# A change to a kernel

A Trainium2 kernel in Tile for eight cores. Each change is traced through the code before it is run; then its result is given, and at the end why.

## The inputs

From the reference program:

~~~python
D_MODEL = 1024
BATCH = 1
SEQ = 1024
DEPTH = 1
CHUNK = 64
POOL_WINDOWS = (2, 4, 8, 16)
POOL_GROUP = 64
D_POOL = POOL_GROUP * len(POOL_WINDOWS)
N_HEADS = 8
HEAD_DIM = 64
D_ATTN = N_HEADS * HEAD_DIM
N_PREV_CHUNKS = 8
BAND = (N_PREV_CHUNKS + 1) * CHUNK
REL_CLIP = 128
N_REL = 2 * REL_CLIP + 1
D_CONV = 256
CONV_WIDTH = 31
D_FF = 4 * D_MODEL
N_BRANCH = 3
IN_SIZES = (D_POOL, D_ATTN, D_ATTN, D_ATTN, 2 * D_CONV, N_BRANCH * D_MODEL)
IN_SPLITS = tuple(int(v) for v in np.cumsum(IN_SIZES)[:-1])
D_IN = int(sum(IN_SIZES))
ALPHA = (2.0 * DEPTH) ** 0.25
BETA = (8.0 * DEPTH) ** -0.25
LN_EPS = 1e-5
NEG_INF = -1e30
kernel_name = "hybrid_chunk_causal_pool_attn_conv_block"
_drawn_inputs = setup_float32
def setup_float32(seed: int = 0) -> dict:
    key = jax.random.key(0)
    ks = jax.random.split(key, 26)
    L, D = DEPTH, D_MODEL
    def nrm(k, shape, scale):
        return jax.random.normal(k, shape, jnp.float32) * scale
    return {
        'x': nrm(ks[0], (BATCH, SEQ, D), 1.0),
        'c': nrm(ks[1], (BATCH, D), 1.0),
        'w_ada': nrm(ks[2], (L, D, 6 * D), 0.5 * D ** -0.5),
        'b_ada': nrm(ks[3], (L, 6 * D), 0.02),
        'w_in': nrm(ks[4], (L, D, D_IN), D ** -0.5),
        'b_gate': nrm(ks[5], (L, N_BRANCH * D), 0.1),
        'w_pool': nrm(ks[6], (L, len(POOL_WINDOWS), POOL_GROUP, POOL_GROUP), POOL_GROUP ** -0.5),
        'pool_scale': 1.0 + nrm(ks[7], (L, D_POOL), 0.1),
        'rel_bias': nrm(ks[8], (L, N_HEADS, N_REL), 0.1),
        'conv_w': nrm(ks[9], (L, CONV_WIDTH, D_CONV), CONV_WIDTH ** -0.5),
        'conv_b': nrm(ks[10], (L, D_CONV), 0.02),
        'conv_ln_g': 1.0 + nrm(ks[11], (L, D_CONV), 0.05),
        'conv_ln_b': nrm(ks[12], (L, D_CONV), 0.02),
        'w_br_pool': nrm(ks[13], (L, D_POOL, D), BETA * D_POOL ** -0.5),
        'w_br_attn': nrm(ks[14], (L, D_ATTN, D), BETA * D_ATTN ** -0.5),
        'w_br_conv': nrm(ks[15], (L, D_CONV, D), BETA * D_CONV ** -0.5),
        'w_o': nrm(ks[16], (L, D, D), BETA * D ** -0.5),
        'ln_mix_g': 1.0 + nrm(ks[17], (L, D), 0.05),
        'ln_mix_b': nrm(ks[18], (L, D), 0.02),
        'w_ff1': nrm(ks[19], (L, D, D_FF), D ** -0.5),
        'b_ff1': nrm(ks[20], (L, D_FF), 0.02),
        'w_ff2': nrm(ks[21], (L, D_FF, D), BETA * D_FF ** -0.5),
        'b_ff2': nrm(ks[22], (L, D), 0.02),
        'ln_ff_g': 1.0 + nrm(ks[23], (L, D), 0.05),
        'ln_ff_b': nrm(ks[24], (L, D), 0.02),
    }
def setup_float32(seed=0):
    import zlib
    import numpy as np
    out = dict(_drawn_inputs(seed))
    spreads = {}
    factors = {'b_ada': 3.627,
     'b_gate': 8.0,
     'pool_scale': 8.0,
     'rel_bias': 31.624,
     'conv_b': 8.0,
     'conv_ln_g': 34.385,
     'conv_ln_b': 64.0,
     'w_br_attn': 3.407,
     'ln_mix_b': 2.924,
     'b_ff1': 8.0,
     'b_ff2': 8.0,
     'ln_ff_b': 2.849}
    for name, (base, spread) in spreads.items():
        noise = np.random.default_rng([zlib.crc32(name.encode()), seed]).standard_normal(out[name].shape)
        drawn = base * np.exp(spread * noise) if base else spread * noise
        out[name] = __import__('jax').numpy.asarray(drawn.astype(out[name].dtype))
    for name, factor in factors.items():
        out[name] = (out[name] * factor).astype(out[name].dtype)
    return out
def setup_inputs():
    return {k: jnp.asarray(v).astype(jnp.bfloat16) for k, v in setup_float32(0).items()}
~~~

## The kernel

This version passes the check below.

~~~python
from contextlib import ExitStack
import numpy as np
import concourse.bass as bass
from concourse import mybir
BF = mybir.dt.bfloat16
F32 = mybir.dt.float32
I32 = mybir.dt.int32
ALU = mybir.AluOpType
ACT = mybir.ActivationFunctionType
ALPHA = 2.0 ** 0.25
EPS = 1e-5
C8 = ("core_a", "core_b", "hbm")
KB = 1024
RSQ = (1.93119314, -1.36475455, 0.43356914)
def input_shard_spec():
    return {
        "c": (None, C8),
        "w_ada": (None, C8, None),
        "rel_bias": (None, C8, None),
        "w_br_pool": (None, None, C8),
        "w_br_attn": (None, None, C8),
        "w_br_conv": (None, None, C8),
    }
def kernel(tc, ins, outs):
    nc = tc.nc
    import ml_dtypes
    bf = ml_dtypes.bfloat16
    G = [list(range(8))]
    def sync_after(inst, dep):
        tc.add_manual_dep(inst.ins, dep.ins.name, mybir.DependencyInfo(mybir.DependencyClass.Sync, mybir.DependencyReason.DATA), reason="order of loads")
    cnt = np.zeros((8, 128, 2, 16), np.float32)
    for r in range(8):
        for tl in range(2):
            for p in range(128):
                w = (2, 4, 8, 16)[tl * 2 + p // 64]
                for t in range(16):
                    cnt[r, p, tl, t] = 1.0 / (min(t + 1, w) if r == 0 else w)
    msk = np.ones((8, 128, 1), np.float32)
    msk[0] = 0.0
    cnt = np.concatenate([cnt.reshape(8, 128, 32), msk], axis=2)
    idf = np.concatenate([np.eye(128), np.eye(128)[::-1]], axis=1).astype(bf)
    ident_d = nc.inline_tensor(idf, name="c_ident")
    cnt_d = nc.inline_tensor(cnt, name="c_cnt")
    w_in = ins["w_in"]
    with (
        tc.sbuf_pool(name="map", bufs=1) as mp,
        tc.sbuf_pool(name="sm", bufs=1) as sm,
        tc.sbuf_pool(name="wk", bufs=2) as wk,
        tc.psum_pool(name="ps2", bufs=2) as ps2,
        tc.psum_pool(name="ps1", bufs=4) as ps1,
        ExitStack() as es,
    ):
        def M(name, shape, off, dt=BF):
            return mp.tile(shape, dt, name=name, offset=int(off * KB))
        def pb2(shape, dt=F32):
            return ps2.tile(shape, dt, name="b2", tag="b2")
        def pb1(shape, dt=F32):
            return ps1.tile(shape, dt, name="b1", tag="b1")
        wf1 = [None] * 8
        wf2 = [None] * 8
        wada = M("wada", [128, 6144], 56)
        wcp = M("wcp", [128, 8, 768], 68)
        UTr = [M(f"UTr{i}", [128, 8, 4, 128], 80 + 8 * i) for i in range(2)]
        dgs = M("dgs", [128, 2, 31, 128], 96)
        qT = M("qT", [128, 1024], 112)
        kT = M("kT", [128, 1024], 114)
        V = M("V", [128, 8, 128], 116)
        B = M("B", [128, 640], 118, F32)
        snegs = [M(f"sneg{i}", [128, 640], 120.5 + 2.5 * i, F32) for i in range(2)]
        Ps = [M(f"P{i}", [128, 640], 125.5 + 1.25 * i) for i in range(2)]
        UTm = M("UTm", [128, 8, 1024], 128)
        wg = M("wg", [128, 8, 3, 128], 144)
        gt = [[M(f"gt{b}{n}", [128, 512], 150 + b + 3 * n) for n in range(2)] for b in range(3)]
        ms = [M(f"m{b}", [128, 512], 156 + b) for b in range(3)]
        x_sb = M("x_sb", [128, 1024], 128)
        xn = M("xn", [128, 1024], 130)
        xo = sm.tile([128, 1024], BF, name="xo")
        uTr = M("uTr", [128, 8, 128], 156)
        wqk = M("wqk", [128, 8, 128], 150)
        wv = M("wv", [128, 8, 64], 152)
        uw = M("uw", [128, 8, 160], 153)
        h2 = M("h2", [128, 2, 160], 176)
        sg = M("sg", [128, 2, 160], 176.625, F32)
        xp = M("xp", [128, 2, 160], 177.875, F32)
        s2 = M("s2", [128, 2, 160], 179.125, F32)
        s4 = M("s4", [128, 2, 160], 180.375, F32)
        s8 = M("s8", [128, 160], 181.625, F32)
        s16 = M("s16", [128, 160], 182.25, F32)
        pt = M("pt", [128, 2, 128], 182.875, F32)
        pp = M("pp", [128, 2, 128], 183.875)
        hc = M("hc", [128, 2, 128], 184.375)
        cn = M("cn", [128, 256], 184.875)
        st_ = M("st_", [128, 2, 128], 185.375, F32)
        sy = M("sy", [128, 2, 128], 186.375, F32)
        PCm = M("PCm", [128, 4, 128], 187.375)
        PTs = [M(f"PT{i}", [128, 640], 86 + 1.25 * i) for i in range(2)]
        wo = M("wo", [128, 8, 1024], 40)
        MAPEND = 188.375
        es.enter_context(tc.manual_schedule())
        pid = nc.sync.partition_id()
        pidp = nc.gpsimd.partition_id()
        c_sb = sm.tile([128, 1], BF, name="c_sb")
        nc.scalar.dma_start(out=c_sb[:], in_=ins["c"][0, :].rearrange("(p o) -> p o", o=1))
        idt = sm.tile([128, 256], BF, name="idt")
        nc.scalar.dma_start(out=idt[:], in_=ident_d[:, :])
        ident = idt[:, 0:128]
        flip = idt[:, 128:256]
        nc.sync.dma_start(out=x_sb[:], in_=ins["x"][0, bass.ds(pid * 128, 128), :])
        cw_sb = sm.tile([31, 256], BF, name="cw_sb")
        nc.scalar.dma_start(out=cw_sb[:], in_=ins["conv_w"][0, :, :])
        nc.scalar.dma_start(out=wada[:, 0:2048], in_=ins["w_ada"][0, :, 0:2048])
        rows1 = sm.tile([48, 128], BF, name="rows1")
        nc.scalar.dma_start(out=rows1[:], in_=ins["b_ada"][0, :].rearrange("(r p) -> r p", p=128))
        h = pid * 64
        for dst, off in ((wqk[:, :, 0:64], 256), (wqk[:, :, 64:128], 768), (wv[:], 1280)):
            nc.sync.dma_start(out=dst, in_=w_in[0, :, bass.ds(h + off, 64)].rearrange("(k p) c -> p k c", p=128))
        rb = ins["rel_bias"]
        ext = nc.dram_tensor("relext", [1, 512], BF)
        HK = sm.tile([128, 4, 128], BF, name="HK")
        tcol = sm.tile([128, 1], BF, name="tcol")
        def hank(t, off, sp, n=128):
            v = t[0:1, off:off + 1]
            return bass.AP(v.tensor, v.offset, [[sp, 128], [1, n]])
        rb2 = rb[0, :, :]
        nc.gpsimd.dma_start(out=ext[0:1, 0:257], in_=rb2)
        nc.gpsimd.dma_start(out=ext[0:1, 257:512].rearrange("o (j e) -> o j e", e=1), in_=bass.AP(rb2.tensor, rb2[0:1, 256:257].offset, [[257, 1], [0, 255], [1, 1]]))
        nc.gpsimd.dma_start(out=HK[:, 0, :], in_=hank(rb2, 1, 1))
        nc.gpsimd.dma_start(out=tcol[:], in_=hank(rb2, 256, 0, 1))
        mhalf = sm.tile([128, 1], F32, name="mhalf")
        nc.vector.memset(mhalf[:], -0.5)
        onesd = sm.tile([128, 128], BF, name="onesd")
        nc.vector.memset(onesd[:], 1.0 / 1024.0)
        nc.vector.memset(qT[64:128, :], 0.0)
        nc.vector.memset(kT[64:128, :], 0.0)
        nc.vector.memset(V[:, :, 64:128], 1.0)
        wpl = sm.tile([128, 2, 128], BF, name="wpl")
        nc.vector.memset(wpl[:], 0.0)
        cntt = sm.tile([128, 33], F32, name="cntt")
        nc.sync.dma_start(out=cntt[:], in_=cnt_d[bass.ds(pid, 1), :, :].rearrange("o p f -> (o p) f"))
        rows2 = sm.tile([8, 128], BF, name="rows2")
        for n, k in enumerate(("conv_b", "conv_ln_g", "conv_ln_b", "pool_scale")):
            nc.sync.dma_start(out=rows2[2 * n:2 * n + 2, :], in_=ins[k][0, :].rearrange("(t p) -> t p", p=128))
        for g in range(4):
            q = g % 2
            nc.sync.dma_start(out=wpl[64 * q:64 * q + 64, g // 2, 64 * q:64 * q + 64], in_=ins["w_pool"][0, g, :, :])
        rows3 = sm.tile([3, 128], BF, name="rows3")
        nc.sync.dma_start(out=rows3[:], in_=ins["b_gate"][0, :].rearrange("(b r p) -> r b p", b=3, p=128)[bass.ds(pid, 1), :, :].rearrange("o b p -> (o b) p"))
        MODR1 = sm.tile([128, 8, 16], F32, name="MODR1")
        MODR2 = sm.tile([128, 8, 32], F32, name="MODR2")
        PC = M("PC", [128, 8, 4, 128], 160)
        OT = [M(f"OT{i}", [128, 4, 512], 168 + 4 * i) for i in range(2)]
        MT = [sm.tile([128, 8, 64], BF, name=f"MT{i}") for i in range(2)]
        shared = [MODR1[:], MODR2[:], UTr[0][:], UTr[1][:], PC[:], OT[0][:], OT[1][:], MT[0][:], MT[1][:]]
        E_ = {}
        with tc.collective(replica_groups=G, shared_outs=shared, sems=9) as cc:
            sems = list(cc.sems)
            def send(dst, src, pat, sizes=None, a2a=False):
                s = sems.pop()
                kw = {"rearrange": pat} if a2a else {"repeat": pat}
                inc = cc.remote_dma_broadcast_einops(dst, src, remote_sem=s, sizes=sizes, **kw)
                cc.wait_inc(s, inc, acquire=[dst])
            def ln_stats(src, n):
                st = wk.tile([128, 2, 6], F32, name="st", tag="st")
                mv = wk.tile([128, 2], F32, name="mv", tag="mv")
                k = (n + 511) // 512
                for i in range(k):
                    nc.vector.bn_stats(st[:, i, :], src[:, i * 512:min(n, (i + 1) * 512)])
                nc.vector.bn_aggr(mv[:], st[:, 0:k, :].rearrange("p a b -> p (a b)"))
                rs = wk.tile([128, 1], F32, name="rs", tag="rs")
                nc.vector.tensor_scalar(rs[:], mv[:, 1:2], EPS, None, ALU.add)
                nc.gpsimd.tensor_tensor(rs[:], rs[:], mhalf[:, 0:1], ALU.pow)
                return mv, rs
            ct = sm.tile([128, 1], F32, name="ct")
            nc.scalar.activation(ct[:], c_sb[:], ACT.Tanh, scale=0.5)
            mv, rs = ln_stats(x_sb, 1024)
            nc.gpsimd.dma_start(out=HK[:, 1, :], in_=hank(ext, 129, 1))
            ca = sm.tile([128, 1], BF, name="ca")
            nc.vector.scalar_tensor_tensor(ca[:], ct[:], 1.0, c_sb[:], ALU.add, ALU.mult)
            for i in range(2):
                nc.vector.tensor_scalar(xn[:, i * 512:(i + 1) * 512], x_sb[:, i * 512:(i + 1) * 512], mv[:, 0:1], rs[:], ALU.subtract, ALU.mult)
            cwp = pb1([128, 2, 32], BF)
            for t in range(2):
                nc.tensor.transpose(cwp[:, t, 0:31], cw_sb[:, t * 128:(t + 1) * 128], ident[0:31, 0:31])
            mp1 = pb1([128, 16])
            for j in range(16):
                nc.tensor.matmul(mp1[:, j:j + 1], wada[:, j * 128:(j + 1) * 128], ca[:], start=True, stop=True)
            mod1 = sm.tile([128, 16], F32, name="mod1")
            nc.scalar.activation(mod1[:], mp1[:], ACT.Copy)
            send(MODR1[:], mod1[:], "R p f -> S p R f")
            def warm(n):
                w = pb2([128, 256])
                for _ in range(n):
                    nc.tensor.matmul(w[:], ident, idt[:], start=True, stop=True)
            tps = []
            for hf in range(2):
                tp = pb1([128, 4, 128], BF)
                tps.append(tp)
                for k in range(4):
                    nc.tensor.transpose(tp[:, k, :], xn[:, (4 * hf + k) * 128:(4 * hf + k + 1) * 128], ident)
            nc.vector.tensor_copy(uTr[:, 0:4, :], tps[0][:])
            lastev = nc.scalar.activation(uTr[:, 4:8, :], tps[1][:], ACT.Copy)
            send(UTr[0][:], uTr[:, 0:4, :], "R p k t -> S p R k t")
            send(UTr[1][:], uTr[:, 4:8, :], "R p k t -> S p R k t")
            rp = pb1([128, 48], BF)
            nc.tensor.transpose(rp[:], rows1[:], ident[0:48, 0:48])
            cw = sm.tile([128, 2, 31], BF, name="cw")
            cwf = sm.tile([128, 11], F32, name="cwf")
            nc.vector.tensor_scalar(cw[:], cwp[:, :, 0:31], 0.5, None, ALU.mult)
            nc.vector.tensor_scalar(cwf[:], cwp[:, 0, 20:31], 0.5, None, ALU.mult)
            nc.gpsimd.tensor_tensor(
                dgs[:, 1, :, :], ident.rearrange("p (o d) -> p o d", o=1).broadcast_to([128, 31, 128]),
                cw[:, 1, :].rearrange("p (j o) -> p j o", o=1).broadcast_to([128, 31, 128]), ALU.mult)
            for i in (2, 3):
                nc.vector.tensor_copy(HK[:, i, :], tcol[:].to_broadcast([128, 128]))
            nc.vector.memset(HK[0:64, 0, 0:64], -1e30)
            nc.vector.memset(HK[64:128, 3, 64:128], -1e30)
            badc = sm.tile([128, 48], F32, name="badc")
            nc.vector.tensor_copy(badc[:], rp[:])
            warm(6)
            bp = pb2([128, 1024])
            for kt, i in enumerate((3, 2, 2, 1, 0)):
                nc.tensor.matmul(bp[:, kt * 128:kt * 128 + 128], HK[:, i, :], flip, start=True, stop=True)
            nc.scalar.activation(B[:], bp[:, 0:640], ACT.Copy)
            warm(14)
            nc.vector.tensor_tensor(
                dgs[:, 0, 0:20, :], ident.rearrange("p (o d) -> p o d", o=1).broadcast_to([128, 20, 128]),
                cw[:, 0, 0:20].rearrange("p (j o) -> p j o", o=1).broadcast_to([128, 20, 128]), ALU.mult)
            for j in range(20, 31):
                nc.scalar.activation(dgs[:, 0, j, :], ident, ACT.Copy, scale=cwf[:, j - 20:j - 19])
            ld0 = nc.sync.dma_start(out=wcp[:, :, 256:768], in_=w_in[0, :, 1792:2304].rearrange("(k p) c -> p k c", p=128))
            sync_after(ld0, lastev)
            nc.sync.dma_start(out=wcp[:, :, 0:256], in_=w_in[0, :, 0:256].rearrange("(k p) c -> p k c", p=128))
            for b in range(3):
                nc.sync.dma_start(
                    out=wg[:, :, b, :],
                    in_=w_in[0, :, bass.ds(pid * 128 + 2304 + 1024 * b, 128)].rearrange("(k p) c -> p k c", p=128))
            nc.sync.dma_start(out=wada[:, 2048:6144], in_=ins["w_ada"][0, :, 2048:6144])
            for hf in range(2):
                nc.sync.dma_start(out=xo[64 * hf:64 * hf + 64, :], in_=ins["x"][0, bass.ds(pid * 64 + 512 * hf, 64), :])
            wbr = M("wbr", [128, 8, 128], 88.5)
            nc.sync.dma_start(out=wbr[:, 0:2, :], in_=ins["w_br_pool"][0, :, :].rearrange("(k p) c -> p k c", p=128))
            nc.sync.dma_start(out=wbr[:, 2:6, :], in_=ins["w_br_attn"][0, :, :].rearrange("(p a) c -> p a c", p=128))
            nc.sync.dma_start(out=wbr[:, 6:8, :], in_=ins["w_br_conv"][0, :, :].rearrange("(k p) c -> p k c", p=128))
            rows4 = sm.tile([72, 128], BF, name="rows4")
            for n, k in enumerate(("ln_mix_g", "ln_mix_b", "b_ff2", "ln_ff_g", "ln_ff_b")):
                nc.sync.dma_start(out=rows4[8 * n:8 * n + 8, :], in_=ins[k][0, :].rearrange("(t p) -> t p", p=128))
            nc.sync.dma_start(out=rows4[40:72, :], in_=ins["b_ff1"][0, :].rearrange("(f p) -> f p", p=128))
            bulk = []
            def bload(out, in_, depth=3):
                ld = nc.sync.dma_start(out=out, in_=in_)
                if len(bulk) >= depth:
                    sync_after(ld, bulk[-depth])
                bulk.append(ld)
                return ld
            for k in range(0, 8, 1):
                bload(out=wo[:, k:k + 1, :], in_=ins["w_o"][0, k * 128:(k + 1) * 128, :].rearrange("(k p) c -> p k c", p=128))
            MOD = sm.tile([128, 48], F32, name="MOD")
            def modred(src, n0, n1):
                nc.vector.tensor_reduce(MOD[:, n0:n1], src.rearrange("p r f -> p f r"), mybir.AxisListType.X, ALU.add)
                nc.vector.scalar_tensor_tensor(MOD[:, n0:n1], MOD[:, n0:n1], 0.5, badc[:, n0:n1], ALU.mult, ALU.add)
            modred(MODR1[:], 0, 16)
            SC1 = sm.tile([128, 8], F32, name="SC1")
            nc.vector.tensor_scalar(SC1[:], MOD[:, 8:16], 1.0, None, ALU.add)
            qk = pb2([128, 2, 512])
            vp = pb1([128, 8, 64])
            for k in range(8):
                nc.vector.tensor_scalar(
                    UTm[:, k, :].rearrange("p (r t) -> p r t", r=8), UTr[k // 4][:, :, k % 4, :],
                    SC1[:, k:k + 1], MOD[:, k:k + 1], ALU.mult, ALU.add)
                for n in range(2):
                    nc.tensor.matmul(qk[:, n, :], wqk[:, k, :], UTm[:, k, n * 512:(n + 1) * 512], start=k == 0, stop=k == 7)
                for i in range(8):
                    nc.tensor.matmul(vp[:, i, :], UTm[:, k, i * 128:(i + 1) * 128], wv[:, k, :], start=k == 0 and i == 0, stop=k == 7 and i == 7)
            for k in range(8):
                nc.scalar.activation(uw[:, k, 32:160], uTr[:, k, :], ACT.Identity, scale=SC1[:, k:k + 1], bias=MOD[:, k:k + 1])
            prev = (pidp + 7) % 8
            nc.gpsimd.tensor_copy(uw[:, :, 0:32], UTm[:].rearrange("p k (r t) -> p r k t", r=8)[:, bass.ds(prev, 1), :, 96:128].rearrange("p o k t -> p (o k) t"))
            for n in range(2):
                if n == 0:
                    nc.vector.tensor_scalar(qT[0:64, 0:512], qk[0:64, 0, :], 0.125, None, ALU.mult)
                    nc.vector.tensor_copy(kT[0:64, 0:512], qk[64:128, 0, :])
                else:
                    nc.scalar.activation(qT[0:64, 512:1024], qk[0:64, 1, :], ACT.Copy, scale=0.125)
                    nc.scalar.activation(kT[0:64, 512:1024], qk[64:128, 1, :], ACT.Copy)
            nc.vector.tensor_copy(V[:, :, 0:64], vp[:])
            es.close()
            es.enter_context(tc.manual_schedule(engines={mybir.EngineType.PE, mybir.EngineType.Pool, mybir.EngineType.SP}))
            oT = [M(f"oT{i}", [64, 512], 90.5 + i) for i in range(2)]
            at = [dict() for _ in range(8)]
            def geo(i):
                j0 = max(0, i - 4)
                return j0, i - j0 + 1
            def aS(i):
                j0, nk = geo(i)
                nn = nk * 128
                S = pb2([128, 1024])
                for a in range(0, nn, 512):
                    w = min(512, nn - a)
                    nc.tensor.matmul(S[:, a:a + w], qT[:, i * 128:i * 128 + 128], kT[:, j0 * 128 + a:j0 * 128 + a + w], start=True, stop=True)
                nmx = wk.tile([128, 1], F32, name="nmx", tag="nmx")
                sneg = snegs[i % 2]
                sme = wk.tile([128, 1], F32, name="sme", tag="sme")
                nc.vector.tensor_tensor_reduce(
                    out=sneg[:, :nn], in0=S[:, :nn], in1=B[:, 640 - nn:640], scale=-1.0, scalar=3.0e38,
                    op0=ALU.add, op1=ALU.min, accum_out=nmx[:])
                nc.scalar.activation(Ps[i % 2][:, :nn], sneg[:, :nn], ACT.Exp, bias=nmx[:], scale=-1.0, accum_out=sme[:])
                at[i]["sme"] = sme
            def aT(i):
                j0, nk = geo(i)
                nn = nk * 128
                P = Ps[i % 2]
                ri = wk.tile([128, 1], F32, name="ri", tag="ri")
                nc.vector.reciprocal(ri[:], at[i]["sme"][:])
                nc.vector.tensor_scalar(P[:, :nn], P[:, :nn], ri[:], None, ALU.mult)
                PTp = pb1([128, 640], BF)
                for t in range(nk):
                    nc.tensor.transpose(PTp[:, t * 128:t * 128 + 128], P[:, t * 128:t * 128 + 128], ident)
                PT = PTs[i % 2]
                at[i]["PT"] = PT
                if i % 2:
                    nc.vector.tensor_copy(PT[:, :nn], PTp[:, :nn])
                else:
                    nc.scalar.activation(PT[:, :nn], PTp[:, :nn], ACT.Copy)
            def aV(i):
                j0, nk = geo(i)
                PT = at[i]["PT"]
                op = pb1([128, 128])
                for t in range(nk):
                    nc.tensor.matmul(op[:], V[:, j0 + t, :], PT[:, t * 128:t * 128 + 128], start=t == 0, stop=t == nk - 1)
                nc.vector.tensor_copy(oT[i // 4][:, (i % 4) * 128:(i % 4) * 128 + 128], op[0:64, :])
            def sendOT(i):
                send(OT[i][:], oT[i][:], "R (b a) t -> S (R b) a t", sizes=dict(a=4))
            zp = {}
            def z(f):
                if not zp:
                    zp["t"] = pb2([128, 2, 512])
                zt = zp["t"][:, f // 3, (f % 3) * 160:(f % 3) * 160 + 160]
                for k in range(8):
                    nc.tensor.matmul(zt, wcp[:, k, f * 128:(f + 1) * 128], uw[:, k, :], start=k == 0, stop=k == 7)
                return zt
            cvf = sm.tile([128, 4, 2], F32, name="cvf")
            cvh = sm.tile([128, 4, 2], F32, name="cvh")
            bgh = sm.tile([128, 3], F32, name="bgh")
            def cols2():
                p = pb1([128, 16], BF)
                nc.tensor.transpose(p[:, 0:8], rows2[:], ident[0:8, 0:8])
                nc.tensor.transpose(p[:, 8:11], rows3[:], ident[0:3, 0:3])
                nc.vector.tensor_copy(cvf[:], p[:, 0:8].rearrange("p (a b) -> p a b", a=4))
                nc.vector.tensor_scalar(cvh[:], p[:, 0:8].rearrange("p (a b) -> p a b", a=4), 0.5, None, ALU.mult)
                nc.vector.tensor_scalar(bgh[:], p[:, 8:11], 0.5, None, ALU.mult)
            def poolmix():
                gp, dv = nc.gpsimd, nc.vector
                dv.tensor_scalar(xp[:, :, 0:32], xp[:, :, 0:32], cntt[:, 32:33], None, ALU.mult)
                dv.tensor_tensor(s2[:, :, 1:160], xp[:, :, 1:160], xp[:, :, 0:159], ALU.add)
                dv.tensor_tensor(s4[:, :, 3:160], s2[:, :, 3:160], s2[:, :, 1:158], ALU.add)
                gp.tensor_tensor(s8[:, 7:160], s4[:, 1, 7:160], s4[:, 1, 3:156], ALU.add)
                gp.tensor_tensor(s16[64:128, 15:160], s8[64:128, 15:160], s8[64:128, 7:152], ALU.add)
                for p0, t, s, w in ((0, 0, s2[:, 0, :], 2), (64, 0, s4[:, 0, :], 4), (0, 1, s8[:], 8), (64, 1, s16[:], 16)):
                    sl = slice(p0, p0 + 64)
                    gp.tensor_scalar(pt[sl, t, 16:128], s[sl, 48:160], 1.0 / w, None, ALU.mult)
                    gp.tensor_tensor(pt[sl, t, 0:16], s[sl, 32:48], cntt[sl, t * 16:t * 16 + 16], ALU.mult)
                gp.tensor_tensor(pp[:], pt[:], xp[:, :, 32:160], ALU.subtract)
            def poolout():
                with tc.high_priority():
                    po = pb1([128, 2, 128])
                    for t in range(2):
                        nc.tensor.matmul(po[:, t, :], wpl[:, t, :], pp[:, t, :], start=True, stop=True)
                    for t in range(2):
                        nc.vector.tensor_scalar(PCm[:, t, :], po[:, t, :], cvf[:, 3, t:t + 1], None, ALU.mult)
            cvp = {}
            def glu():
                for t in range(2):
                    nc.scalar.activation(sg[:, t, :], zp[4 + t], ACT.Tanh, scale=0.5)
                for t in range(2):
                    nc.vector.scalar_tensor_tensor(h2[:, t, :], sg[:, t, :], 1.0, zp[2 + t], ALU.add, ALU.mult)
                nc.vector.tensor_scalar(h2[:, :, 0:32], h2[:, :, 0:32], cntt[:, 32:33], None, ALU.mult)
            def conv(t, j0, j1):
                if not cvp:
                    cvp["p"] = pb1([128, 2, 128])
                cp = cvp["p"]
                for j in range(j0, j1):
                    nc.tensor.matmul(cp[:, t, :], dgs[:, t, j, :], h2[:, t, 2 + j:130 + j], start=j == 0, stop=j == 30)
                if j1 == 31:
                    nc.vector.tensor_scalar(hc[:, t, :], cp[:, t, :], cvf[:, 0, t:t + 1], None, ALU.add)
            def convln1():
                with tc.high_priority():
                    tp = pb1([128, 256], BF)
                    for t in range(2):
                        nc.tensor.transpose(tp[:, t * 128:(t + 1) * 128], hc[:, t, :], ident)
                    mv, rs = ln_stats(tp[:], 256)
                    nc.vector.tensor_scalar(cn[:], tp[:], mv[:, 0:1], rs[:], ALU.subtract, ALU.mult)
            def convln2():
                with tc.high_priority():
                    tq = pb1([128, 2, 128], BF)
                    for t in range(2):
                        nc.tensor.transpose(tq[:, t, :], cn[:, t * 128:(t + 1) * 128], ident)
                    for t in range(2):
                        nc.scalar.activation(st_[:, t, :], tq[:, t, :], ACT.Tanh, scale=cvh[:, 1, t:t + 1], bias=cvh[:, 2, t:t + 1])
                        nc.vector.tensor_scalar(sy[:, t, :], tq[:, t, :], cvh[:, 1, t:t + 1], cvh[:, 2, t:t + 1], ALU.mult, ALU.add)
                    nc.vector.scalar_tensor_tensor(PCm[:, 2:4, :], st_[:], 1.0, sy[:], ALU.add, ALU.mult)
            def sendPC():
                send(PC[:], PCm[:], "R p f t -> S p R f t")
            gps = {}
            def gate_a(b, n):
                gps[b, n] = pb1([128, 512])
                for k in range(4):
                    nc.tensor.matmul(gps[b, n][:], wg[:, k, b, :], UTm[:, k, n * 512:(n + 1) * 512], start=k == 0, stop=False)
            def gate_b(b, n):
                for k in range(4, 8):
                    nc.tensor.matmul(gps[b, n][:], wg[:, k, b, :], UTm[:, k, n * 512:(n + 1) * 512], start=False, stop=k == 7)
            def gate_e(b, n):
                nc.scalar.activation(gt[b][n][:], gps[b, n][:], ACT.Tanh, bias=bgh[:, b:b + 1], scale=0.5)
            def gate(b, n):
                gate_a(b, n)
                gate_b(b, n)
                gate_e(b, n)
            def branch(n):
                with tc.high_priority():
                    for b, fts in ((0, (0, 1)), (2, (6, 7)), (1, (2, 3, 4, 5))):
                        ps = pb1([128, 512])
                        for ft in fts:
                            if b == 0:
                                rhs = PC[:, 4 * n:4 * n + 4, ft, :]
                            elif b == 2:
                                rhs = PC[:, 4 * n:4 * n + 4, ft - 4, :]
                            else:
                                rhs = OT[n][:, ft - 2, :]
                            nc.tensor.matmul(ps[:], wbr[:, ft, :], rhs, start=ft == fts[0], stop=ft == fts[-1])
                        nc.vector.scalar_tensor_tensor(ms[b][:], gt[b][n][:], 1.0, ps[:], ALU.add, ALU.mult)
                        if b == 2:
                            nc.vector.tensor_tensor(ms[0][:], ms[0][:], ms[2][:], ALU.add)
                    mT = M(f"mT{n}", [128, 8, 64], 84 + n)
                    nc.vector.tensor_tensor(mT[:].rearrange("p s t -> p (s t)"), ms[0][:], ms[1][:], ALU.add)
                    send(MT[n][:], mT[:], "R p S t -> S p R t", a2a=True)
            def ada2():
                p = pb1([128, 32])
                for j in range(32):
                    nc.tensor.matmul(p[:, j:j + 1], wada[:, 2048 + j * 128:2048 + (j + 1) * 128], ca[:], start=True, stop=True)
                mod2 = sm.tile([128, 32], F32, name="mod2")
                nc.vector.tensor_copy(mod2[:], p[:])
                send(MODR2[:], mod2[:], "R p f -> S p R f")
            GM = sm.tile([128, 8], F32, name="GM")
            SC2 = sm.tile([128, 8], F32, name="SC2")
            BG = sm.tile([128, 8], F32, name="BG")
            rc4 = sm.tile([128, 72], F32, name="rc4")
            axT = M("axT", [128, 8, 128], 80, F32)
            def cols4():
                with tc.high_priority():
                    p = pb1([128, 72], BF)
                    nc.tensor.transpose(p[:], rows4[:], ident[0:72, 0:72])
                    nc.vector.tensor_copy(rc4[:], p[:])
                    modred(MODR2[:], 16, 48)
                    nc.vector.tensor_scalar(GM[:], MOD[:, 16:24], 0.5, None, ALU.mult)
                    nc.vector.tensor_scalar(SC2[:], MOD[:, 32:40], 1.0, None, ALU.add)
                    nc.vector.tensor_tensor(BG[:], rc4[:, 16:24], MOD[:, 40:48], ALU.mult)
                    expand()
            XP = {n: sm.tile([128, 8, 64], BF, name="xp_" + n) for n in ("H2", "GF", "BF", "G5")}
            for i, n in enumerate(("G1", "B1", "S2")):
                XP[n] = M("xp_" + n, [128, 8, 64], 92.5 + i)
            def expand():
                for n, src in (("G1", rc4[:, 0:8]), ("B1", rc4[:, 8:16]), ("S2", SC2[:]), ("H2", MOD[:, 24:32]), ("GF", rc4[:, 24:32]), ("BF", rc4[:, 32:40]), ("G5", MOD[:, 40:48])):
                    nc.gpsimd.tensor_copy(XP[n][:], src.rearrange("p (d o) -> p d o", o=1).broadcast_to([128, 8, 64]))
            def xoT():
                p = pb1([128, 8, 128], BF)
                for k in range(8):
                    nc.tensor.transpose(p[:, k, :], xo[:, k * 128:(k + 1) * 128], ident)
                nc.scalar.activation(axT[:], p[:], ACT.Copy, scale=ALPHA)
            for f in (2, 4, 3, 5):
                zp[f] = z(f)
            glu()
            aS(0)
            cols2()
            zp[0] = z(0)
            zp[1] = z(1)
            for t in range(2):
                nc.scalar.activation(xp[:, t, :], zp[t], ACT.Copy)
            poolmix()
            aS(1)
            conv(0, 0, 31)
            aT(0)
            aS(2)
            conv(1, 0, 16)
            aV(0)
            aT(1)
            conv(1, 16, 31)
            convln1()
            aS(3)
            aT(2)
            aV(1)
            gate_a(0, 0)
            aS(4)
            aV(2)
            convln2()
            poolout()
            sendPC()
            aT(3)
            gate_b(0, 0)
            gate_e(0, 0)
            aS(5)
            aV(3)
            sendOT(0)
            aT(4)
            ada2()
            aS(6)
            gate_a(2, 0)
            aV(4)
            aT(5)
            aS(7)
            gate_b(2, 0)
            gate_e(2, 0)
            aV(5)
            aT(6)
            gate_a(1, 0)
            aV(6)
            aT(7)
            gate_b(1, 0)
            gate_e(1, 0)
            aV(7)
            sendOT(1)
            branch(0)
            xoT()
            cols4()
            gate_a(0, 1)
            gate_b(0, 1)
            gate_e(0, 1)
            for i in range(8):
                wf1[i] = M(f"wf1_{i}", [128, 8, 512], 8 * i if i < 5 else 56 + 8 * (i - 5))
                for kh in range(4):
                    bload(out=wf1[i][:, 2 * kh:2 * kh + 2, :], in_=ins["w_ff1"][0, 256 * kh:256 * kh + 256, i * 512:(i + 1) * 512].rearrange("(k p) c -> p k c", p=128))
            w2o = [96, 104, 112, 120, 144, 152, 80, 88]
            hb = [dict() for _ in range(2)]
            def lnsub(stp, xh, src, gx):
                with tc.high_priority():
                    mb = wk.tile([128, 64], BF, name="mb", tag="mb")
                    sq = wk.tile([128, 64], F32, name="sq", tag="sq")
                    v = wk.tile([128, 64], F32, name="v64", tag="v64")
                    y0 = wk.tile([128, 64], I32, name="y0", tag="y0")
                    y1 = wk.tile([128, 64], F32, name="y1", tag="y1")
                    rs = wk.tile([128, 64], BF, name="rs64", tag="rs64")
                    yf = y0[:].bitcast(F32)
                    nc.vector.tensor_copy(y1[:], stp[:, 0:64])
                    nc.vector.tensor_copy(mb[:], stp[:, 0:64])
                    nc.vector.tensor_tensor(sq[:], y1[:], y1[:], ALU.mult)
                    nc.vector.tensor_tensor(xh[:], src, bc(mb), ALU.subtract)
                    nc.vector.scalar_tensor_tensor(v[:], stp[:, 64:128], EPS, sq[:], ALU.add, ALU.subtract)
                    nc.vector.tensor_tensor(xh[:], xh[:], gx[:], ALU.mult)
                    nc.vector.tensor_scalar(y0[:], v[:].bitcast(I32), -0.5, 1597063007.0, ALU.mult, ALU.add)
                    nc.vector.tensor_tensor(sq[:], yf, yf, ALU.mult)
                    nc.vector.tensor_tensor(sq[:], sq[:], v[:], ALU.mult)
                    nc.vector.tensor_scalar(y1[:], yf, RSQ[2], None, ALU.mult)
                    nc.vector.scalar_tensor_tensor(sq[:], sq[:], RSQ[1] / RSQ[2], sq[:], ALU.add, ALU.mult)
                    nc.vector.scalar_tensor_tensor(rs[:], sq[:], RSQ[0] / RSQ[2], y1[:], ALU.add, ALU.mult)
                    nc.vector.tensor_tensor(xh[:], xh[:], bc(rs), ALU.mult)
            def bc(t):
                return t[:].rearrange("p (o t) -> p o t", o=1).broadcast_to([128, 8, 64])
            def stat_mm(src):
                stp = pb1([128, 128])
                for d in range(8):
                    nc.tensor.matmul(stp[:], onesd[:], src[:, d, :, :].rearrange("p a t -> p (a t)"), start=d == 0, stop=d == 7)
                return stp
            def mk(n, nm, shape, off, dt=BF):
                return M(f"{nm}{n}", shape, (176 if n == 0 else 168) + off, dt)
            def chain(n):
                b = hb[n]
                b["rq"] = mk(n, "rq", [128, 8, 2, 64], 0)
                b["xq"] = mk(n, "xq", [128, 8, 2, 64], 2)
                b["q"] = mk(n, "q", [128, 8, 64], 4, F32)
                b["xh"] = mk(n, "xh", [128, 8, 64], 6)
                b["u2"] = mk(n, "u2", [128, 8, 64], 7)
                rq, xq, q, xh, u2 = b["rq"], b["xq"], b["q"], b["xh"], b["u2"]
                pss = [pb1([128, 4, 64]) for _ in range(2)]
                for d in range(8):
                    ps = pss[d % 2]
                    for k in range(8):
                        nc.tensor.matmul(ps[:, d // 2, :], wo[:, k, d * 128:(d + 1) * 128], MT[n][:, k, :], start=k == 0, stop=k == 7)
                    with tc.high_priority():
                        nc.vector.scalar_tensor_tensor(rq[:, d, 0, :], ps[:, d // 2, :], GM[:, d:d + 1], axT[:, d, n * 64:n * 64 + 64], ALU.mult, ALU.add)
                        nc.scalar.activation(rq[:, d, 1, :], rq[:, d, 0, :], ACT.Square)
                yield
                stp = stat_mm(rq)
                lnsub(stp, xh, rq[:, :, 0, :], XP["G1"])
                with tc.high_priority():
                    nc.vector.tensor_tensor(xq[:, :, 0, :], xh[:], XP["B1"][:], ALU.add)
                    nc.vector.tensor_tensor(xq[:, :, 1, :], xq[:, :, 0, :], xq[:, :, 0, :], ALU.mult)
                yield
                stp = stat_mm(xq)
                lnsub(stp, xh, xq[:, :, 0, :], XP["S2"])
                with tc.high_priority():
                    nc.vector.tensor_tensor(u2[:], xh[:], XP["H2"][:], ALU.add)
                for d in range(8):
                    nc.scalar.activation(q[:, d, :], xq[:, d, 0, :], ACT.Identity, scale=ALPHA, bias=BG[:, d:d + 1])
                yield
            hT = [M(f"hT{n}", [128, 32, 64], 160 + 4 * n) for n in range(2)]
            ffts = [M(f"fft{i}", [128, 8, 64], 184.375 + 2 * i, F32) for i in range(2)]
            fps = {}
            def ff1(n, g, parts=(0, 1)):
                if 0 in parts:
                    fps[n, g] = pb1([128, 8, 64])
                ps = fps[n, g]
                u2 = hb[n]["u2"]
                for hf in parts:
                    for f in range(4 * hf, 4 * hf + 4):
                        for k in range(8):
                            nc.tensor.matmul(ps[:, f, :], wf1[2 * g + f // 4][:, k, (f % 4) * 128:(f % 4 + 1) * 128], u2[:, k, :], start=k == 0, stop=k == 7)
                if 1 not in parts:
                    return
                t = ffts[(g + n) % 2]
                b1 = rc4[:, 40 + 8 * g:48 + 8 * g]
                hs = hT[n][:, 8 * g:8 * g + 8, :]
                if (g + n) % 2:
                    for f in range(8):
                        nc.scalar.activation(t[:, f, :], ps[:, f, :], ACT.Relu, bias=b1[:, f:f + 1])
                    nc.gpsimd.tensor_tensor(hs, t[:], t[:], ALU.mult)
                else:
                    nc.vector.tensor_tensor(t[:], ps[:], b1.rearrange("p (f o) -> p f o", o=1).broadcast_to([128, 8, 64]), ALU.add)
                    nc.vector.scalar_tensor_tensor(hs, t[:], 0.0, t[:], ALU.max, ALU.mult)
            accs = [pb2([128, 2, 512]) for _ in range(2)]
            acc = [a[:, :, 0:256].rearrange("p e (d t) -> p e d t", d=4) for a in accs]
            def ff2(n, c):
                for d in range(8):
                    for f in range(4):
                        nc.tensor.matmul(acc[n][:, d % 2, d // 2, :], wf2[c][:, f, d * 128:(d + 1) * 128], hT[n][:, 4 * c + f, :], start=c == 0 and f == 0 and d < 2, stop=c == 7 and f == 3 and d >= 6)
            c0 = chain(0)
            next(c0)
            gate_a(1, 1)
            next(c0)
            gate_b(1, 1)
            gate_e(1, 1)
            gate(2, 1)
            next(c0)
            branch(1)
            for i in range(8):
                wf2[i] = M(f"wf2_{i}", [128, 4, 1024], w2o[i])
                for kh in range(4):
                    bload(out=wf2[i][:, kh:kh + 1, :], in_=ins["w_ff2"][0, i * 512 + kh * 128:i * 512 + kh * 128 + 128, :].rearrange("(k p) c -> p k c", p=128), depth=4)
            ff1(0, 0)
            c1 = chain(1)
            next(c1)
            ff1(0, 1, (0,))
            next(c1)
            ff1(0, 1, (1,))
            ff1(0, 2)
            ff1(0, 3, (0,))
            next(c1)
            ff1(0, 3, (1,))
            ff2(0, 0)
            ff2(0, 1)
            for g in range(4):
                ff1(1, g)
            for c in range(2, 8):
                ff2(0, c)
        OUTA = [M(f"OUTA{i}", [64, 8, 1024], 128 if i == 0 else 56) for i in range(2)]
        with tc.collective(replica_groups=G, shared_outs=[OUTA[0][:], OUTA[1][:]], sems=2) as cc:
            sems = list(cc.sems)
            def final(n):
                b = hb[n]
                rq, q, xh = b["rq"], b["q"], b["xh"]
                for e in range(2):
                    nc.vector.tensor_tensor(rq[:, e::2, 0, :], acc[n][:, e, :, :], XP["G5"][:, e::2, :], ALU.mult)
                    nc.vector.tensor_tensor(rq[:, e::2, 0, :], rq[:, e::2, 0, :], q[:, e::2, :], ALU.add)
                    nc.scalar.activation(rq[:, e::2, 1, :], rq[:, e::2, 0, :], ACT.Square)
                yield
                stp = stat_mm(rq)
                lnsub(stp, xh, rq[:, :, 0, :], XP["GF"])
                yT = mk(n, "yT", [128, 8, 64], 7)
                nc.vector.tensor_tensor(yT[:], xh[:], XP["BF"][:], ALU.add)
                yield
                tp = pb1([64, 8, 128], BF)
                for d in range(8):
                    nc.tensor.transpose(tp[:, d, :], yT[:, d, :], ident)
                y = mk(n, "y", [64, 1024], 2)
                nc.vector.tensor_copy(y[:, 0:512], tp[:, 0:4, :].rearrange("p d t -> p (d t)"))
                nc.scalar.activation(y[:, 512:1024], tp[:, 4:8, :].rearrange("p d t -> p (d t)"), ACT.Copy)
                inc = cc.remote_dma_broadcast_einops(OUTA[n][:], y[:], remote_sem=sems[n], repeat="R p f -> S p R f")
                cc.wait_inc(sems[n], inc, acquire=[OUTA[n][:]])
                nc.sync.dma_start(out=outs[0][0, n * 512:(n + 1) * 512, :].rearrange("(r p) f -> p r f", p=64), in_=OUTA[n][:])
                yield
            f0 = final(0)
            next(f0)
            ff2(1, 0)
            ff2(1, 1)
            next(f0)
            for c in range(2, 6):
                ff2(1, c)
            next(f0)
            ff2(1, 6)
            ff2(1, 7)
            f1 = final(1)
            next(f1)
            next(f1)
            next(f1)
~~~

## The check

Each version is built for the chip and then run in the instruction-level simulator with its race detector on. The run must end, and the outputs must be finite and agree with the reference within bounds. A version can fail by a data race, a semaphore race, a deadlock, NaN or inf, wrong values, a read of memory that it has not written, or a refusal by the build. The simulator fills memory that was never written with NaN and refuses most reads of bytes that still belong to an earlier tile. Tile gives a tile its slot at its first write; tiles of one tag take their slots in the order in which the code first writes them, while other ready work may be reordered; a deadlock over slots is found when the kernel is built.

## Change 1, to the kernel above

~~~diff
--- before.py
+++ after.py
@@ -2,6 +2,8 @@
 import numpy as np
 import concourse.bass as bass
 from concourse import mybir
+from concourse.kernels.custom_comms.operand import DstId, remote_transfer
+from concourse.libnrt import PhysicalAddress, get_dma_mask_from_physical, logical_to_physical_core_id
 BF = mybir.dt.bfloat16
 F32 = mybir.dt.float32
 I32 = mybir.dt.int32
@@ -415,7 +417,7 @@
                 gate_b(b, n)
                 gate_e(b, n)
             def branch(n):
-                with tc.high_priority():
+                with (tc.high_priority() if n == 0 else ExitStack()):
                     for b, fts in ((0, (0, 1)), (2, (6, 7)), (1, (2, 3, 4, 5))):
                         ps = pb1([128, 512])
                         for ft in fts:
@@ -454,11 +456,11 @@
                     nc.vector.tensor_scalar(SC2[:], MOD[:, 32:40], 1.0, None, ALU.add)
                     nc.vector.tensor_tensor(BG[:], rc4[:, 16:24], MOD[:, 40:48], ALU.mult)
                     expand()
-            XP = {n: sm.tile([128, 8, 64], BF, name="xp_" + n) for n in ("H2", "GF", "BF", "G5")}
+            XP = {n: sm.tile([128, 8, 64], BF, name="xp_" + n) for n in ("H2", "G5")}
             for i, n in enumerate(("G1", "B1", "S2")):
                 XP[n] = M("xp_" + n, [128, 8, 64], 92.5 + i)
             def expand():
-                for n, src in (("G1", rc4[:, 0:8]), ("B1", rc4[:, 8:16]), ("S2", SC2[:]), ("H2", MOD[:, 24:32]), ("GF", rc4[:, 24:32]), ("BF", rc4[:, 32:40]), ("G5", MOD[:, 40:48])):
+                for n, src in (("G1", rc4[:, 0:8]), ("B1", rc4[:, 8:16]), ("S2", SC2[:]), ("H2", MOD[:, 24:32]), ("G5", MOD[:, 40:48])):
                     nc.gpsimd.tensor_copy(XP[n][:], src.rearrange("p (d o) -> p d o", o=1).broadcast_to([128, 8, 64]))
             def xoT():
                 p = pb1([128, 8, 128], BF)
@@ -650,30 +652,63 @@
             for c in range(2, 8):
                 ff2(0, c)
         OUTA = [M(f"OUTA{i}", [64, 8, 1024], 128 if i == 0 else 56) for i in range(2)]
-        with tc.collective(replica_groups=G, shared_outs=[OUTA[0][:], OUTA[1][:]], sems=2) as cc:
+        GBr = [M(f"gbr{i}", [64, 1024], 40 + 2 * i) for i in range(2)]
+        for t, k in zip(GBr, ("ln_ff_g", "ln_ff_b")):
+            nc.sync.dma_start(out=t[:], in_=ins[k][0:1, :].broadcast_to([64, 1024]))
+        with tc.collective(replica_groups=G, shared_outs=[OUTA[0][:], OUTA[1][:]], sems=4) as cc:
             sems = list(cc.sems)
+            def to_rank0(dst, src, sem):
+                for arm in tc.SwitchCoreId([mybir.EngineType.Pool], n=512):
+                    rk = arm.logical % 8
+                    ph = logical_to_physical_core_id(arm.logical - rk, arm.node_id_4 & 1, trn_type="TRN2")
+                    free = get_dma_mask_from_physical(int(arm) % 128, ph)
+                    es_ = [e for e in range(16) if free >> e & 1]
+                    es_ = (es_[4:8] + es_[12:16]) if len(es_) == 16 else es_[:8]
+                    mask = sum(1 << e for e in es_)
+                    to = DstId(rid=arm.pa.rid, pnc=PhysicalAddress.from_phys(ph).pnc)
+                    cc.remote_dma_fused([remote_transfer(dst_ids=[to], dma_engine_mask=mask, remote_sem=sem.sem, src=src, dst=dst[:, rk, :])])
+                    if rk == 0:
+                        cc.wait_inc(sem, 64, acquire=[dst])
             def final(n):
                 b = hb[n]
-                rq, q, xh = b["rq"], b["q"], b["xh"]
+                rq, q = b["rq"], b["q"]
                 for e in range(2):
                     nc.vector.tensor_tensor(rq[:, e::2, 0, :], acc[n][:, e, :, :], XP["G5"][:, e::2, :], ALU.mult)
                     nc.vector.tensor_tensor(rq[:, e::2, 0, :], rq[:, e::2, 0, :], q[:, e::2, :], ALU.add)
                     nc.scalar.activation(rq[:, e::2, 1, :], rq[:, e::2, 0, :], ACT.Square)
                 yield
-                stp = stat_mm(rq)
-                lnsub(stp, xh, rq[:, :, 0, :], XP["GF"])
-                yT = mk(n, "yT", [128, 8, 64], 7)
-                nc.vector.tensor_tensor(yT[:], xh[:], XP["BF"][:], ALU.add)
+                sp = pb1([64, 2])
+                for d in range(8):
+                    for e in range(2):
+                        nc.tensor.matmul(sp[:, e:e + 1], rq[:, d, e, :], onesd[:, 0:1], start=d == 0 and e == 0, stop=d == 7 and e == 1)
+                tp = [pb1([64, 4, 128], BF) for _ in range(2)]
+                for d in range(8):
+                    nc.tensor.transpose(tp[d // 4][:, d % 4, :], rq[:, d, 0, :], ident)
+                def col(nm, dt=F32, w=1):
+                    return wk.tile([64, w], dt, name=nm, tag=nm)
+                mv, nv, v, y0, y1, rs, nm = col("fmv", F32, 2), col("fnv"), col("fv"), col("fy0", I32), col("fy1"), col("frs"), col("fnm")
+                yf = y0[:].bitcast(F32)
+                with tc.high_priority():
+                    nc.vector.tensor_copy(mv[:], sp[:])
+                    nc.vector.scalar_tensor_tensor(nv[:], mv[:, 0:1], mv[:, 0:1], mv[:, 1:2], ALU.mult, ALU.subtract)
+                    nc.vector.tensor_scalar(v[:], nv[:], -1.0, EPS, ALU.mult, ALU.add)
+                    nc.vector.tensor_scalar(y0[:], v[:].bitcast(I32), -0.5, 1597063007.0, ALU.mult, ALU.add)
+                    nc.vector.tensor_tensor(nv[:], yf, yf, ALU.mult)
+                    nc.vector.tensor_scalar(y1[:], yf, RSQ[2], None, ALU.mult)
+                    nc.vector.tensor_tensor(nv[:], nv[:], v[:], ALU.mult)
+                    nc.vector.scalar_tensor_tensor(nv[:], nv[:], RSQ[1] / RSQ[2], nv[:], ALU.add, ALU.mult)
+                    nc.vector.scalar_tensor_tensor(rs[:], nv[:], RSQ[0] / RSQ[2], y1[:], ALU.add, ALU.mult)
+                    nc.vector.scalar_tensor_tensor(nm[:], mv[:, 0:1], -1.0, rs[:], ALU.mult, ALU.mult)
                 yield
-                tp = pb1([64, 8, 128], BF)
-                for d in range(8):
-                    nc.tensor.transpose(tp[:, d, :], yT[:, d, :], ident)
                 y = mk(n, "y", [64, 1024], 2)
-                nc.vector.tensor_copy(y[:, 0:512], tp[:, 0:4, :].rearrange("p d t -> p (d t)"))
-                nc.scalar.activation(y[:, 512:1024], tp[:, 4:8, :].rearrange("p d t -> p (d t)"), ACT.Copy)
-                inc = cc.remote_dma_broadcast_einops(OUTA[n][:], y[:], remote_sem=sems[n], repeat="R p f -> S p R f")
-                cc.wait_inc(sems[n], inc, acquire=[OUTA[n][:]])
-                nc.sync.dma_start(out=outs[0][0, n * 512:(n + 1) * 512, :].rearrange("(r p) f -> p r f", p=64), in_=OUTA[n][:])
+                nc.vector.tensor_scalar(y[:, 0:512], tp[0][:].rearrange("p d t -> p (d t)"), mv[:, 0:1], rs[:], ALU.subtract, ALU.mult)
+                nc.scalar.activation(y[:, 512:1024], tp[1][:].rearrange("p d t -> p (d t)"), ACT.Identity, scale=rs[:], bias=nm[:])
+                for e in range(2):
+                    sl = slice(512 * e, 512 * e + 512)
+                    nc.vector.tensor_tensor(y[:, sl], y[:, sl], GBr[0][:, sl], ALU.mult)
+                    nc.vector.tensor_tensor(y[:, sl], y[:, sl], GBr[1][:, sl], ALU.add)
+                    to_rank0(OUTA[n][:, :, sl], y[:, sl], sems[2 * n + e])
+                    nc.sync.dma_start(out=outs[0][0, n * 512:(n + 1) * 512, sl].rearrange("(r p) f -> p r f", p=64), in_=OUTA[n][:, :, sl])
                 yield
             f0 = final(0)
             next(f0)
~~~

### Trace

1. The hunks, in order.
 - Imports: `DstId`, `remote_transfer`, `PhysicalAddress`, `get_dma_mask_from_physical`, `logical_to_physical_core_id`.
 - `branch(n)`: `tc.high_priority()` only for n == 0; n == 1 gets an empty `ExitStack()`.
 - `XP` loses "GF" and "BF" (two `sm` tiles of 1 KiB per partition); `expand()` loses their two Pool copies.
 - `GBr[0..1]`, [64, 1024] bf16, at 40 and 42 KiB, loaded on SP with a partition broadcast.
 - The second collective: sems 2 to 4. New `to_rank0`, a switch over 512 core ids on Pool.
 - `final(n)`: statistics in PSUM `sp` [64, 2], transposes into two `b1` tiles, seven [64, 1 or 2] `wk` tags, affine after the transpose, output in two column halves through four semaphores.

2. `branch(1)` without priority. Its instructions, operands and the order of its `pb1` tiles are unchanged. PE, Pool and SP keep the written order under `tc.manual_schedule(engines=...)`; only Vector work may move. `ms[b]` and `gt[b][1]` keep their tracked dependencies. The next users of `b1` slots, `ff1(0, 0)` and `chain(1)`, follow in PE order, and the Vector reads that free the slots depend only on earlier PE output. No cycle appears here.

3. Are "GF" and "BF" still read? The old readers were `lnsub(stp, xh, rq[:, :, 0, :], XP["GF"])` and `XP["BF"][:]`; both are removed. "G5" stays in `XP` and in `expand()`. `rc4[:, 24:40]` becomes unread, which is harmless. Closed.

4. `GBr` bytes: [40, 42) and [42, 44) KiB. `wo` covers 40 to 56, `wf1[4]` ends at 40, `wf1[5]` starts at 56. The last reader of `wo` is `chain(1)` on PE, through `wo[:, k, d * 128:(d + 1) * 128]`, run before `for g in range(4): ff1(1, g)`. The SP loads of `GBr` follow all of the `wf2` loads in SP order, so a wait for `wo` cannot hold back a `wf2` load. The source broadcast repeats a source only, which the Trainium skill allows for a DMA. `GBr[0]` holds gain, `GBr[1]` bias, 64 partitions, equal to those of `y`. Closed.

5. Statistics. `sp[:, e:e + 1]` takes lhsT `rq[:, d, e, :]` [128, 64] and rhs `onesd[:, 0:1]` [128, 1], so the output is [64, 1]. Trip d=0, e=0 has start, clearing the bank's bits on partitions 0 to 63. Trip d=0, e=1 has no start: does it add to stale data? Column 1's bit was just cleared, so it overwrites, as the Trainium skill's PSUM page states for a matmul without the first flag. d=4 adds in both columns; d=7, e=1 carries stop. With `onesd` = 1/1024 the columns are the mean and the mean square. Other tiles are in other banks, so nothing between clears these bits.

6. The column algebra. `nv` = mean·mean − E2 = −var; `v` = −nv + EPS. `y0` is the same integer estimate as in `lnsub`; `nv` = y0²·v, then (nv + RSQ1/RSQ2)·nv, then (nv + RSQ0/RSQ2)·(RSQ2·y0), the same polynomial as before. `nm` = −mean·rs. So the Vector half gives (x − mean)·rs and the Scalar half rs·x + nm: equal. Each instruction has at most one PSUM tensor. The write to `y` is to SBUF in bf16. Values agree.

7. PSUM slots. `acc[0]` and `acc[1]` hold the two `b2` slots (2 banks each), `b1` holds four one-bank slots. `final(n)` uses three: `sp`, `tp[0]`, `tp[1]`. `sp` is read by `tensor_copy(mv...)`, `tp[0]` by Vector, `tp[1]` by Scalar, in different banks, so those two cannot collide. In the sequence, `f1` comes after all readers of `f0` have been issued. Each transpose [128, 64] to [64, 128] writes 256 contiguous bytes, an even run on a 4-byte boundary. Closed.

8. Space. The seven `wk` tags have two slots of a few padded bytes, far less than the 2 KiB given back by "GF" and "BF". `y` sits at offset 2 over `xq`, last read in `chain(n)`; length 2 KiB, so `q` at 4 is not touched. Closed.

9. Ordering of the halves. `y[:, 0:512]` gets Vector normalise, multiply, add, then the send; `y[:, 512:1024]` gets the Scalar write, then Vector, then the send. No instruction writes a half after its send, and n = 0 and n = 1 use different bytes (178 and 170 KiB). No overwrite under an open send is seen.

10. Semaphore counts. `sems[2 * n + e]` gives indices 0, 1, 2, 3: each is used by one transfer. Each sender's mask has eight engines (`es_[4:8] + es_[12:16]` or `es_[:8]`). Eight senders, core 0 included, with one increment per engine give 64, matching `cc.wait_inc(sem, 64, acquire=[dst])`. Is 64 met early? Only these eight transfers target it, so 64 needs all. Whether the builder treats the wait in 64 exclusive arms as one wait is not printed. Pool on core 0 waits for half 0 before sending half 1; the other cores send without waiting, so no cycle forms.

11. Who writes `OUTA` before its reads? The destination in every arm is `pnc=PhysicalAddress.from_phys(ph).pnc` with `ph` built from `arm.logical - rk`, that is core 0 of the group. Before the change `repeat="R p f -> S p R f"` delivered to every core, and every core ran `cc.wait_inc`. Now take core 3: it sends into `dst[:, 3, :]` of core 0, no core sends to it, and `if rk == 0` skips its wait and its acquire.

12. The next line is outside the switch and has no condition: `nc.sync.dma_start(out=outs[0][0, n * 512:(n + 1) * 512, sl]..., in_=OUTA[n][:, :, sl])`. Core 3 runs it four times. For n=0 it reads 128 to 144 KiB, whose last writer there is `UTm` (after `x_sb` and `xn`); for n=1, 56 to 72 KiB, last written as `wf1[5]` and `wf1[6]`. No instruction on core 3 or any other wrote those bytes under the name `OUTA`. All of cores 1 to 7 do this.

13. Does anything shield those reads? Listing `OUTA` in `shared_outs` claims the buffer, but writes no data. The simulator refuses most reads of bytes that still belong to an earlier tile; NaN fills only memory that was never written. Even a permissive read would leave stale activations or weights in the output of cores 1 to 7. It would be harmless only if the claim alone moves ownership and only core 0's output is compared; neither is printed.

14. Weighing. The arithmetic, PSUM, slots and counts close. The read of `OUTA` on seven of eight cores without a write there is certain on every schedule, and comes at the first output DMA, before any comparison of values. Wrong values on the other cores would be the later form of the same fault. The remaining doubt is the treatment of claimed buffers and of outputs away from core 0, since the routing to core 0 is deliberate. Forecast: refusal of the read of another tile's bytes.

Verdict before the run: it reads memory that it has not written, or goes out of bounds (chance of passing: 38 in 100).

### Result

The version read memory that it had not written, or went out of bounds.

~~~text
concourse.bass_interp.WorkerFailure: Worker process crashed during simulation: 8 (exit code 1)
Worker 8 raised RuntimeError: Attempt to read data for sbuf tensor OUTA0_2188 (id: 185) accessed memory that's potentially conflicting with
- UTm_122 (line 56, id: 19)
~~~

## Trying a fix

Steps 11 to 13 found this fault: `OUTA0_2188` is `OUTA[0]` at 128 KiB, and `UTm_122` holds those bytes on worker 8, likely a core away from rank 0. The output read needs to run only in the arm whose rank announces and acquires the arrivals.

~~~diff
--- before.py
+++ after.py
@@ -658,5 +658,5 @@
         with tc.collective(replica_groups=G, shared_outs=[OUTA[0][:], OUTA[1][:]], sems=4) as cc:
             sems = list(cc.sems)
-            def to_rank0(dst, src, sem):
+            def to_rank0(dst, src, sem, out):
                 for arm in tc.SwitchCoreId([mybir.EngineType.Pool], n=512):
                     rk = arm.logical % 8
@@ -670,4 +670,5 @@
                     if rk == 0:
                         cc.wait_inc(sem, 64, acquire=[dst])
+                        nc.gpsimd.dma_start(out=out, in_=dst)
             def final(n):
                 b = hb[n]
@@ -708,6 +709,5 @@
                     nc.vector.tensor_tensor(y[:, sl], y[:, sl], GBr[0][:, sl], ALU.mult)
                     nc.vector.tensor_tensor(y[:, sl], y[:, sl], GBr[1][:, sl], ALU.add)
-                    to_rank0(OUTA[n][:, :, sl], y[:, sl], sems[2 * n + e])
-                    nc.sync.dma_start(out=outs[0][0, n * 512:(n + 1) * 512, sl].rearrange("(r p) f -> p r f", p=64), in_=OUTA[n][:, :, sl])
+                    to_rank0(OUTA[n][:, :, sl], y[:, sl], sems[2 * n + e], outs[0][0, n * 512:(n + 1) * 512, sl].rearrange("(r p) f -> p r f", p=64))
                 yield
             f0 = final(0)
~~~

All four output reads now sit in the rank 0 arms, behind the 64 increments, and no other core touches `OUTA` locally. Pool on core 0 waits before its next send, but no peer send depends on it, so no cycle forms. The DMA fits the Pool-only switch. The open risks are outputs left unwritten on seven cores, if they are compared, and the handling of an ordinary Pool DMA inside the arms. Chance of passing: 62 in 100.

The patched version passed the check.

The run confirms that keeping the output stores in the rank 0 arms removes the refused read, and that an ordinary Pool DMA inside an arm builds and runs; the patched version was not run on a chip. The patch cures the fault and keeps the routing to core 0. On core 0 Pool now holds for each arrival before its next send. The label of worker 8 remains a guess.

## Why change 1 failed

The rule is the simulator's: most reads may not meet bytes that still belong to an earlier tile, and this DMA's read of `OUTA` is one of them. The join pads the other arms up to 64, so a store after it is released with no data arrived. Earlier `repeat="R p f -> S p R f"` filled `OUTA` on every core.

On a chip seven cores would store stale activations or weights; whether their `outs[0]` is used or shared is not printed, so harm is unclear (not run).

The trace in hindsight. The forecast was right, and by the true cause; steps 11 and 12 decided it. Step 10 is false for change 1 in "Pool on core 0 waits for half 0 before sending half 1": as called in this kernel, `cc.wait_inc` itself executes nothing, and the dependent store stood on SP. In the patched version Pool does wait, because the store is now issued there. Step 2's "only Vector work may move" holds for `branch(1)` alone: Scalar is not in `engines=...` either, so elsewhere its work may move too. Step 10's one increment per engine rested on unseen lines; the patched version keeps the 64 and the arms and passes. Step 13's doubt about ownership is settled: listing `OUTA` in `shared_outs` did not give the bytes to `OUTA` for that read. Its other doubt, whether only core 0's output counts, is answered in part: the patched version stores only there and passes. No separate second fault showed.

To carry over. When a broadcast to all cores becomes a send to one core, check that every later read of the destination buffer is confined to the receiving core, unless the other core has filled the buffer in some other way: no data arrives there, and a join after the switch releases it all the same.
